# A change to a kernel

A Trainium2 kernel in raw Bass. Each change is traced through the code before it is run; then its result is given, and at the end why.

## The inputs

From the reference program:

~~~python
D_MODEL = 1024
BATCH = 1
SEQ = 256
DEPTH = 2
N_A_LAYERS = DEPTH // 2
N_B_LAYERS = DEPTH - N_A_LAYERS
CHUNK = 128
GMLP_WIDTH = 2 * D_MODEL
GMLP_GROUPS = 16
GMLP_GROUP_DIM = GMLP_WIDTH // GMLP_GROUPS
N_HEADS = 16
HEAD_DIM = D_MODEL // N_HEADS
Q_BLOCK = 128
FFN_HIDDEN = -(-8 * D_MODEL // (3 * 256)) * 256
EPS = 1e-6
CHUNK_2 = 64
HEAD_DIM_2 = 64
ROPE_THETA = 10000.0
D_FF = 2816
DSA_Q_BLOCK = 32
A_HEADS = D_MODEL // (4 * HEAD_DIM_2)
A_VDIM = 2 * HEAD_DIM_2
B_HEADS = D_MODEL // (2 * HEAD_DIM_2)
IDX_HEADS = 8
IDX_DIM = 32
TOPK_MAX = 256
C_HEADS = D_MODEL // HEAD_DIM_2
C_LEFT_CHUNKS = 8
MAX_REL = 256
REL_TABLE = MAX_REL + CHUNK_2
MIX_WIDTH = A_HEADS * A_VDIM + B_HEADS * HEAD_DIM_2
EVEN_SIZES = (2 * A_HEADS * HEAD_DIM_2, 2 * A_HEADS * HEAD_DIM_2, A_HEADS * A_VDIM,
              B_HEADS * HEAD_DIM_2, B_HEADS * HEAD_DIM_2, B_HEADS * HEAD_DIM_2,
              IDX_HEADS * IDX_DIM, IDX_DIM, IDX_HEADS)
EVEN_PROJ = sum(EVEN_SIZES)
def setup_inputs(seed=0):
    out = dict(first_inputs(seed))
    for name, value in second_inputs(seed + 1).items():
        if name != "x":
            out[name + "_2"] = value
    return out
def setup_inputs(seed=0):
    import zlib
    import numpy as np
    out = dict(_drawn_inputs(seed))
    spreads = {}
    factors = {'a_b_in': 5.176,
     'a_ln_g': 4.747,
     'a_ln_b': 52.954,
     'kv_ada_b': 2.995,
     'k_norm_g': 4.038,
     'b_q_norm_g': 3.518,
     'even_subln_2': 60.931,
     'odd_rel_bias_2': 5.204,
     'norm_g_2': 2.816}
    for name, (base, spread) in spreads.items():
        noise = np.random.default_rng([zlib.crc32(name.encode()), seed]).standard_normal(out[name].shape)
        drawn = base * np.exp(spread * noise) if base else spread * noise
        out[name] = __import__('jax').numpy.asarray(drawn.astype(out[name].dtype))
    for name, factor in factors.items():
        out[name] = (out[name] * factor).astype(out[name].dtype)
    return out
~~~

## The kernel

This version passes the check below. Parts that the changes do not touch are left out, as marked.

~~~python
from contextlib import ExitStack
import numpy as np
import concourse.bass as bass
from concourse import mybir
F32 = mybir.dt.float32
F32R = mybir.dt.float32r
ALU = mybir.AluOpType
ACT = mybir.ActivationFunctionType
AX_X = mybir.AxisListType.X
D = 1024
T = 256
F = 2816
# ... lines 13 to 17 left out
NRAW, NW = 7, 4
# ... lines 19 to 22 left out
    def add(name, src, lead, kt, groups, first=0):
        out.append((name, kt, [[(src, lead, g)] if isinstance(g, list) else g for g in groups], first))
# ... lines 25 to 71 left out
    out, at = [], 0
# ... lines 73 to 77 left out
def stream():
    main = []
    for name, kt, groups, first in projections():
        for gi, parts in enumerate(groups, first):
            parts = list(parts)
            for k0, k in k_pieces(kt) if width(parts) > 128 else [(0, kt)]:
                main.append(("mm", parts, k0, k, width(parts), (name, gi)))
    def piece(src, lead, c, at):
        return ("ada", [(src, lead, cols(256 * c, 256))], 0, 8, 256, at + c)
    ada = [piece("ada_w", (0,), c, 0) for c in range(24)]
    ada += [piece("kv_ada_w", (), c, 48) for c in range(8)]
# ... lines 89 to 95 stand in the diff
        for (a0, b0), (a1, b1) in zip(marks, marks[1:]):
            if a0 <= i < a1 and given < b0 + -(-(i + 1 - a0) * (b1 - b0) // (a1 - a0)):
                items.append(ada.pop(0))
                given += 1
    assert not ada
    items.append(("rows", [("x", (0,), cols(0, 1024))], 0, 2, 1024, "x"))
    items += [("rows", [("norm_g_2", (l,), cols(0, 1024))], 0, 1, 48, ("gains", l)) for l in range(2)]
    out, off = [], 0
    for kind, parts, k0, k, n, tag in items:
        out.append((kind, off, parts, k0, k, n, tag))
        off += 128 * k * n
# ... lines 107 to 120 left out
def constants():
# ... lines 122 to 128 left out
    def rope(d):
        inv = np.float32(10000.0) ** (-np.arange(0, d, 2, dtype=np.float32) / np.float32(d))
        ang = np.arange(T, dtype=np.float32)[None, :] * inv.astype(np.float32)[:, None]
        rows = p % (d // 2)
# ... lines 133 to 149 left out
NORMS = {"a_out": dict(hv=1, early=True, halve=False), "dn0": dict(hv=2, early=True, halve=False),
# ... lines 151 to 159 left out
        self.sem, self.n, self.at = sem, 0, {}
# ... lines 161 to 171 left out
    def wait_ge(self, signal, key):
        v = signal.value(key, self.counting)
        if v > self.seen.get(id(signal), 0):
            self.seen[id(signal)] = v
            self.e.wait_ge(signal.sem, v)
    def then_inc(self, ins, signal, key):
        signal.n += 1
        signal.at[key] = signal.n
        ins.then_inc(signal.sem, 1)
class Ring:
    def __init__(self, bufs):
        self.bufs, self.turn, self.place, self.ends, self.before = bufs, 0, {}, {}, {}
# ... lines 184 to 187 left out
        before = self.before[key] = self.ends.get(i)
        self.ends[i] = end
        return self.bufs[i], before
    def of(self, key):
        return self.bufs[self.place.get(key, 0)]
# ... lines 193 to 196 left out
def build(nc, c_d, w_d, col_d, cst_d, x_d, row_d, bs_d, ws_d, rel_d, out_d):
    ctx = ExitStack()
    with ctx:
# ... lines 200 to 207 left out
        at = [0]
# ... lines 209 to 224 left out
        hh = sb("hh", [128, 8, T], F32R)
# ... lines 226 to 253 left out
        xs = place("xs", [128, 2, D], F32, side)
        junk = [place(f"junk{i}", [128, 512], F32, side + 8192 + 2048 * i) for i in range(2)]
        out_t = place("out_t", [128, 8, T], F32, side)
        hf = place("hf", [128, 8, 128], F32, side + 12288)
# ... lines 258 to 306 left out
        PRE = {"a_out": ("pre_ffn_g", 0, 4, 3), "dn0": ("kv_norm_g", 0, 13, 12), "q": ("pre_mix_g", 1, 7, 6),
               "o": ("pre_ffn_g", 1, 10, 9)}
        DER = {key: n for n, key in enumerate(["first", "a_out", "dn0", "q", "o"] + [("row", n) for n in ("a_out", "dn0", "o", "dn1")])}
        def inputs_of(name):
            if name in PRE:
                return der[:, DER[name], :], modcols(PRE[name][3])
            return pcols("norm_g", PLAIN[name]), None
        PLAIN = {"dn1": 0, "dn2": 2, "even_out": 4, "dn3": 6, "dn4": 8, "odd_out": 10}
        STAT, OVER = {"y": 0, "x": 4}, {"y": 8, "x": 9}
        RY, RX = OVER["y"], OVER["x"]
        def sums(name, m, o):
            return ss[:, list(NORMS).index(name), m, o:o + 1]
# ... lines 319 to 335 left out
        pairs = Ring([Pair(0), Pair(1), Pair(2)])
        fillp = Ring([Pair(0)])
        misc = Ring([bank[6], bank[7]])
# ... lines 339 to 345 left out
        of_group = {}
# ... lines 347 to 353 left out
        s_wh, s_wl, s_ada = signal("weight_hi"), signal("weight_lo"), signal("ada_taken")
        s_mm, s_stat, s_aux = signal("weights_multiplied"), signal("squares_summed"), signal("side_matmuls")
        s_sc, s_tr, s_pv = signal("scores"), signal("turned"), signal("values")
        s_hi, s_lo = signal("x_hi"), signal("x_lo")
        s_cact, s_sq, s_root, s_bias = signal("cact"), signal("squares"), signal("root"), signal("half_sums")
        s_gate, s_sideact = signal("gate"), signal("side_act")
        s_exp, s_pt = signal("exp"), signal("turned_copied")
        s_rs, s_mod, s_x, s_y = signal("rs"), signal("mod"), signal("x_new"), signal("y_scaled")
# ... lines 362 to 364 left out
        for name, gi in of_group:
# ... lines 366 to 428 left out
                    pass
            later.clear()
        FOX_NEEDS = [(16, 0, "second"), (16, 5, "own")]
        EVEN_NEEDS = [(8, 0, "b")]
        ODD_NEEDS = [(16, 0, "second"), (16, 5, "own")]
        def fox_rate(i):
            return i % 5 < 4
        def even_rate(i):
            return 3 if i < 9 else 1
        def odd_rate(i):
            return 1
# ... lines 440 to 446 stand in the diff
        def tensor_program(e):
            q = Queue(e)
            def mm(out, lhsT, rhs, start, stop):
                return e.matmul(out, lhsT, rhs, start=start, stop=stop, skip_group_check=True)
            def weights(j):
                kind, off, parts, k0, kt, n, tag = items[pieces[j]]
                w_h = wh[j % NW][:, 0:kt * n].rearrange("p (k n) -> p k n", k=kt)
                w_l = low[pieces[j] % NRAW][:, 0:kt * n].rearrange("p (k n) -> p k n", k=kt)
                return w_h, w_l, k0, kt, n
            def group(name, gi, src, end, ring=pairs, between=None):
                js = of_group[(name, gi)]
                pair, before = ring.begin((name, gi), end)
                hi, lo, key = src
                for j in js:
                    if between and j == js[1]:
                        between()
                    w_h, w_l, k0, kt, n = weights(j)
# ... lines 464 to 467 left out
                    def ready(s, k):
                        for half in range(2):
                            q.wait_ge(s, key(k0 + k, half))
                    if before and j == js[0]:
                        q.wait_ge(*before)
                    q.wait_ge(s_wh, j)
                    if j == js[-1]:
                        for m in range(nm):
                            for k in range(kt):
# ... lines 477 to 480 left out
                                q.wait_ge(s_wl, j)
                                ins = product(m, k, w_l, hi, False, k == kt - 1)
                            if m == nm - 1:
                                q.then_inc(ins, s_mm, (name, gi, "end"))
                                s_mm.at["piece", j] = s_mm.n
                            yield
                    else:
                        for k in range(kt):
# ... lines 489 to 491 left out
                            q.wait_ge(s_wl, j)
# ... lines 493 to 497 left out
                            if k == kt - 1:
                                q.then_inc(ins, s_mm, ("piece", j))
                            yield
            def row_products(name, gi, j, k, m, src, ring):
                js = of_group[(name, gi)]
                hi, lo, key = src
                w_h, w_l, k0, kt, n = weights(j)
                out = ring.of((name, gi)).rows[:, m, 0:n]
                at = k0 + k
                cols_ = slice(128 * m, 128 * m + 128)
                q.wait_ge(s_wh, j)
                q.wait_ge(s_hi, key(at, m))
                mm(out, hi[:, at, cols_], w_h[:, k, :], j == js[0] and k == 0, False)
                q.wait_ge(s_wl, j)
                mm(out, hi[:, at, cols_], w_l[:, k, :], False, False)
                q.wait_ge(s_lo, key(at, m))
                last = j == js[-1] and k == kt - 1
                ins = mm(out, lo[:, at, cols_], w_h[:, k, :], False, last)
                if last:
                    q.then_inc(ins, s_mm, (name, gi, m))
                    if m == 1:
# ... lines 519 to 524 stand in the diff
                    q.wait_ge(*before)
            def row_group(name, gi, src, end, ring=pairs, between=None, upto=None):
                js = of_group[(name, gi)]
                row_begin(name, gi, end, ring)
                for j in js[:upto]:
                    if between and j == js[1]:
                        between()
                    kt = items[pieces[j]][4]
                    if j == js[-1]:
                        for m in range(2):
                            for k in range(kt):
                                row_products(name, gi, j, k, m, src, ring)
                            yield
                    else:
                        for k in range(kt):
# ... lines 540 to 547 left out
            def rows(*args, **kw):
                run(row_group(*args, **kw))
            def tile_by_tile(name, gi, js, src, at=()):
                at = dict(at)
                n = 0
                for m in range(2):
                    for j in js:
                        for k in range(items[pieces[j]][4]):
                            for work in at.pop(n, ()):
                                work()
                            row_products(name, gi, j, k, m, src, pairs)
                            n += 1
                for step in sorted(at):
                    for work in at[step]:
                        work()
            def h(v):
                return hh, hl, lambda k, m: ("h", v, k, m)
            def hid(v):
                return hidh, hidl, lambda k, m: ("hid", v, k // 4, m)
            def stats(name):
                b, before = misc.begin(("stat", name), (s_root, name))
                q.wait_ge(s_set, "ones")
                for i in range(8):
                    q.wait_ge(s_sq, (name, i))
                    sq = ta.of(("sq", name, i // 4))[:, i % 4, :]
                    q.then_inc(mm(b[:, 0:T], ones, sq, i == 0, i == 7), s_stat, (name, i))
            def turn_h(hv, m, c, src, ready):
# ... lines 575 to 581 left out
                q.then_inc(ins, s_aux, ("hT", hv, m, c))
            def turning(name, m, c):
                def work():
                    o = NORMS[name]
                    if o["early"]:
                        turn_h(o["hv"], m, c, xs, (s_x, ("xs", name, m, c)))
                    else:
                        turn_h(o["hv"] or 14, m, c, x, (s_x, (name, m, c)))
                return work
            def tail(name, src):
                js = of_group[(name, 1)][-2:]
                n = sum(items[pieces[j]][4] for j in js)
                first, then = (2 * n, 2 * n + 1) if NORMS[name]["early"] else (n + 5, n + 6)
                tile_by_tile(name, 1, js, src, {first: [turning(name, 0, 0)], then: [turning(name, 0, 1)]})
# ... lines 596 to 603 stand in the diff
                tail(name, src)
            def gain_row(name):
                for c in range(2):
                    b, before = misc.begin(("row", name, c), (s_sideact, ("row", name, c)))
                    if before:
                        q.wait_ge(*before)
                    q.wait_ge(s_side, ("diagonal", name))
                    dg = tb.of(("row", name))[:, :, :].rearrange("p a (b t) -> p (a b) t", b=2)
                    for i in range(4):
                        ins = mm(b[:, 128 * i:128 * i + 128], ones, dg[:, 4 * c + i, :], i == 0, True)
                    q.then_inc(ins, s_aux, ("row", name, c))
            def rs_row(name):
                b, before = misc.begin(("rs", name), (s_side, ("rs", name)))
# ... lines 617 to 621 left out
                q.then_inc(ins, s_aux, ("rs", name))
            def turn_hid(f, i):
                s = tb.of(("hid", f, i))[:, :, :].rearrange("p (a b) t -> p a (b t)", a=2)
                for m in range(2):
# ... lines 626 to 631 left out
                    q.then_inc(ins, s_aux, ("hidT", f, i, m))
# ... lines 633 to 649 left out
            def small_tiles(key, ring, lhsT, rhs, of, end):
                for n in range(2):
# ... lines 652 to 659 left out
                    q.then_inc(ins, s_aux, (key, n))
# ... lines 661 to 723 left out
            def even_fill():
# ... lines 725 to 733 left out
                for n in range(2):
# ... lines 735 to 739 left out
                    q.then_inc(ins, s_aux, ("oa", n))
# ... lines 741 to 846 left out
            for qb in (1, 0):
                nk = 128 * (qb + 1)
                for jj in (0, 1):
                    used = [pairs.begin(("ix", qb, jj, n), (s_sideact, ("rl", qb, 4 * jj + 2 * n + 1))) for n in range(2)]
                    for j in range(4):
# ... lines 852 to 855 left out
                        q.then_inc(ins, s_aux, ("ix", qb, 4 * jj + j))
# ... lines 857 to 890 left out
        class Ahead:
# ... lines 892 to 924 left out
            def steps(self, name, gi, mode):
                js = of_group[(name, gi)]
                for j in js:
                    self.upto(j)
                    kt, n = items[pieces[j]][4:6]
# ... lines 930 to 934 left out
        def scalar_program(e):
            q = Queue(e)
            def make(i, part, parts):
# ... lines 938 to 943 left out
                if j >= NW:
                    q.wait_ge(s_mm, ("piece", j - NW))
                q.then_inc(e.activation(wh[j % NW][:, c], raw[i % NRAW][:, c], ACT.Copy), s_wh, (j, part))
# ... lines 947 to 956 left out
            def first_root():
# ... lines 958 to 960 left out
                q.then_inc(e.activation(root[:, :], b[:, 0:T], ACT.Sqrt, bias=eps[:, 0:1], scale=1.0 / D), s_root, "x0")
            def first_h(tiles):
                for m in tiles:
                    s = tb.of(("h", 0, m - m % 2))
                    q.wait_ge(s_y, ("h", 0, m))
                    q.then_inc(e.activation(hh[:, m, :], s[:, m % 4, :], ACT.Identity, bias=modcols(0)[:, m:m + 1]), s_hi, ("h", 0, m, 1))
                    s_hi.at["h", 0, m, 0] = s_hi.n
            def half_square(key, src, m, half):
                name, which = key
                o = STAT[which] + half
                q.then_inc(e.activation(junk[half][:, :], src, ACT.Square, accum_out=sums(name, m, o)), s_sq, (*key, m, half))
            def half_bias(key, m):
                name, which = key
                halved = which == "y" and NORMS[name]["halve"]
                q.wait_ge(s_set, "eps")
                q.wait_ge(s_sq, (*key, m, 0))
                o = STAT[which]
                q.then_inc(e.activation(sums(name, m, o + 2), sums(name, m, o), ACT.Identity, bias=(eps4 if halved else eps)[:, 0:1],
                                        scale=(4.0 if halved else 1.0) / D), s_bias, (*key, m))
            def root_of(key, m):
                name, which = key
                halved = which == "y" and NORMS[name]["halve"]
                o = STAT[which]
                q.wait_ge(s_bias, (*key, m))
                q.wait_ge(s_sq, (*key, m, 1))
                q.then_inc(e.activation(sums(name, m, o + 3), sums(name, m, o + 1), ACT.Sqrt, bias=sums(name, m, o + 2),
                                        scale=(4.0 if halved else 1.0) / D), s_root, (*key, m))
            def y_square(name, g, m):
                q.wait_ge(s_mm, (name, g, m))
                half_square((name, "y"), bank_of(name, g, m), m, g)
            def y_first(name):
                for m in range(2):
                    y_square(name, 0, m)
                    half_bias((name, "y"), m)
            def hi_of(hv, m, c):
                if hv == 3:
                    q.wait_ge(s_mm, (H_FREE[3], 1, m))
                    src = h3[:, m, 4 * c:4 * c + 4, :]
                else:
                    src = hf[:, 4 * c:4 * c + 4, :]
                q.wait_ge(*hf_done(hv, m, c))
# ... lines 1002 to 1034 stand in the diff
                        q.wait_ge(s_aux, ("hT", 14, m, 1))
                        q.then_inc(e.activation(out_t[:, 4:8, 128 * m:128 * m + 128],
                                                misc.of(("hT", 14, m, 1))[:, :].rearrange("p (c t) -> p c t", c=4), ACT.Copy),
                                   s_sideact, ("out", m))
            def gain_row(name, before):
                for c in range(2):
                    q.wait_ge(s_aux, ("row", name, c))
                    if before:
                        q.wait_ge(s_y, (before, 1, 1))
                    q.then_inc(e.activation(gain[:, 512 * c:512 * c + 512], misc.of(("row", name, c))[:, :], ACT.Copy),
                               s_sideact, ("row", name, c))
            def hid_hi(hv, i):
                nt = 4 if i < 5 else 2
                for m in range(2):
                    q.wait_ge(s_aux, ("hidT", hv - 1, i, m))
                    b = misc.of(("hidT", hv - 1, i, m))[:, 0:128 * nt].rearrange("p (c t) -> p c t", c=nt)
                    q.then_inc(e.activation(hidh[:, 4 * i:4 * i + nt, 128 * m:128 * m + 128], b, ACT.Copy), s_hi, ("hid", hv, i, m))
# ... lines 1052 to 1056 left out
            def ffn(f, name, before=None):
                t, dn = str(f), "dn" + str(f)
                scaled = not NORMS[name]["early"]
                for i in range(6):
# ... lines 1061 to 1071 left out
                    for m in range(2):
                        q.wait_ge(s_mm, (*gate, m))
                        kw = {}
                        if scaled:
                            q.wait_ge(s_rs, (name, "x", m))
                            kw = dict(scale=sums(name, m, RX))
                        q.then_inc(e.activation(a[:, m, 0:128 * nt], pairs.of(gate).rows[:, m, 0:128 * nt], ACT.Silu, **kw),
# ... lines 1079 to 1083 left out
            def head_squares(key, ring=pairs):
# ... lines 1085 to 1087 left out
                q.wait_ge(s_mm, (name, gi, "end"))
# ... lines 1089 to 1091 left out
            def head_roots(key, ring=misc, scale=1.0 / 64):
# ... lines 1093 to 1095 left out
                for n in range(2):
                    q.wait_ge(s_aux, (key, n))
                    b = ring.of((key, n)).rearrange("p (m t) -> p m t", m=2)
                    q.then_inc(e.activation(s[:, 2 * n:2 * n + 2, :], b, ACT.Ln, bias=eps[:, 0:1], scale=scale), s_root, (key, n))
                q.wait_ge(s_root, (key, 1))
                q.then_inc(e.activation(s[:, :, :], s[:, :, :], ACT.Exp, scale=-0.5), s_sideact, ("hn", key))
            def rope_copy(name, gi, end, ring=pairs):
# ... lines 1103 to 1105 left out
                q.wait_ge(s_mm, (name, gi, "end"))
                q.then_inc(e.activation(ta.of((key,))[:, :, :], ring.of((name, gi)).tiles, ACT.Copy), s_sq, (key,))
            def scaled_rows(key, dst, name, gi, rc, ring=pairs):
                for n in range(2):
                    q.wait_ge(s_mm, (name, gi, n))
                    q.wait_ge(s_rs, (rc, "x", n))
                    q.then_inc(e.activation(dst[:, n, :], ring.of((name, gi)).rows[:, n, :], ACT.Copy, scale=sums(rc, n, RX)),
                               s_sideact, ("v", key, n))
            def gate_sigmoid(g, ring):
                q.wait_ge(s_mm, (("gate", "gate1")[g], 0, "end"))
                q.then_inc(e.activation(gT[:, 4 * g:4 * g + 4, :], ring.of((("gate", "gate1")[g], 0)).tiles, ACT.Sigmoid),
                           s_gate, ("gate", g))
            def attention(kind, us, fill, rate, needs, split):
                later = []
                def exps(u):
                    for s in range(len(u["subs"])):
# ... lines 1122 to 1127 left out
                        q.then_inc(e.activation(pb[:, 0:nk], Sb.of(key)[:, 0:nk], ACT.Exp, scale=-1.0, bias=st[:, k, 0:1],
# ... lines 1129 to 1142 left out
            def tile_hi(hv, tile, src, ready):
                q.wait_ge(s_mm, last_mm(H_FREE[hv]))
                q.wait_ge(*ready)
                q.then_inc(e.activation(hh[:, tile, :], src, ACT.Copy), s_hi, ("h", hv, tile, 1))
# ... lines 1147 to 1158 left out
            def waiting(kind, hv, src):
# ... lines 1160 to 1232 left out
            def gelu_u(g):
# ... lines 1234 to 1238 left out
                for m in range(4):
                    ins = e.activation(a[:, m, :], pairs.of(("a_u", g)).tiles[:, m, :], ACT.Gelu_apprx_tanh,
                                       bias=colat("a_b_u", 4 * g + m))
# ... lines 1242 to 1254 left out
            def values(key, name, gi, dst):
                for m in range(2):
                    q.wait_ge(s_mm, (name, gi, m))
                    q.then_inc(e.activation(dst[:, m, :], pairs.of((name, gi)).rows[:, m, :], ACT.Copy), s_sideact, (key, m))
# ... lines 1259 to 1265 left out
            q.then_inc(e.activation(lf[1][:, :], lf[1][:, :], ACT.Exp, scale=-1.0), s_sideact, "lf_exp")
            q.wait_ge(s_sideact, "lf_exp")
            q.then_inc(e.activation(lf[1][:, :], lf[1][:, :], ACT.Ln, bias=1.0), s_sideact, "lf_ln")
# ... lines 1269 to 1286 left out
            q.wait_ge(s_aux, "lam")
            q.then_inc(e.activation(el, misc.of("lam")[:, 0:2], ACT.Exp), s_sideact, "lam")
# ... lines 1289 to 1302 left out
            for qb in (1, 0):
                nk = 128 * (qb + 1)
                for j in range(8):
# ... lines 1306 to 1308 left out
                    q.wait_ge(s_aux, ("ix", qb, j))
                    p = pairs.of(("ix", qb, j // 4, j % 4 // 2))
                    q.then_inc(e.activation(s[:, 0:nk], p.rows[:, j % 2, 0:nk], ACT.Relu), s_sideact, ("rl", qb, j))
# ... lines 1312 to 1336 left out
        def vector_program(e):
# ... lines 1338 to 1342 left out
            def make(i, part, parts):
# ... lines 1344 to 1361 left out
                q.wait_ge(s_wh, (j, part))
                q.then_inc(tt(low[i % NRAW][:, c], r[:, c], wh[j % NW][:, c], ALU.subtract), s_wl, (j, part))
                s_wl.at[j] = s_wl.n
            ahead = Ahead(make)
            def scaled(key, gains, sec, add_one):
                q.wait_ge(s_mod, ("sec", sec))
                q.wait_ge(s_ld["col"], 0)
                q.then_inc(stt(der[:, DER[key], :], modcols(sec), 1.0 if add_one else 0.0, gains, ALU.add, ALU.mult),
                           s_side, ("der", key))
            def first_h_of(j, acols, ready):
                q.wait_ge(s_rs, "x0")
# ... lines 1373 to 1376 left out
                for m in (2 * j, 2 * j + 1):
                    o = s[:, m % 4, :]
                    q.then_inc(stt(o, xT[:, m, :], acols[:, m:m + 1], rsx[:, :], ALU.mult, ALU.mult), s_y, ("h", 0, m))
                for m in (2 * j, 2 * j + 1):
                    q.wait_ge(s_hi, ("h", 0, m, 1))
                    q.then_inc(stt(hl[:, m, :], s[:, m % 4, :], modcols(0)[:, m:m + 1], hh[:, m, :], ALU.add, ALU.subtract),
                               s_lo, ("h", 0, m, 1))
                    s_lo.at["h", 0, m, 0] = s_lo.n
            def y_gain(name, g, m):
                key = ("yg", name, m)
                if g == 0:
                    _, before = tb.begin(key, (s_x, (name, m, 1)))
                    if before:
                        q.wait_ge(*before)
                if "row" in NORMS[name]:
                    q.wait_ge(s_gain, name)
                else:
                    q.wait_ge(s_sideact, ("row", name, 1))
                q.wait_ge(s_sq, (name, "y", m, g))
                q.then_inc(tt(tokens(tb.of(key))[:, 512 * g:512 * g + 512], bank_of(name, g, m), gain[:, 512 * g:512 * g + 512],
                              ALU.mult), s_y, (name, g, m))
            def y_first(name):
                for m in range(2):
                    y_gain(name, 0, m)
            def over_root(key, m):
                name, which = key
# ... lines 1403 to 1409 stand in the diff
                    k = slice(4 * c, 4 * c + 4)
                    b = misc.of(("hT", hv, m, c))[:, :].rearrange("p (c t) -> p c t", c=4)
                    o = h3[:, m, k, :] if hv == 3 else hf[:, k, :]
                    key = ("hf", hv, m, c)
                    if shift is None:
                        q.then_inc(tt(o, b, along(acols[:, k]), ALU.mult), s_y, key)
                    else:
                        q.then_inc(tt(o, b, along(acols[:, k]), ALU.mult), s_side, key)
                        q.wait_ge(s_side, key)
                        q.then_inc(tt(o, o, along(shift[:, k]), ALU.add), s_y, key)
                if hv != 3:
                    lo_parts(hv, m)
            def lo_parts(hv, m):
# ... lines 1423 to 1429 stand in the diff
                        s_lo.at["h", hv, i, m] = s_lo.n
                last_hf[0] = (s_lo, ("h", hv, 7, m))
            last_hf = [None]
            def new_x(name, m):
                over_root((name, "y"), m)
                q.wait_ge(s_rs, (name, "y", m))
                for c in range(2):
                    f = slice(512 * c, 512 * c + 512)
                    q.wait_ge(s_y, (name, c, m))
                    q.then_inc(stt(x[:, m, f], tokens(tb.of(("yg", name, m)))[:, f], sums(name, m, RY), x[:, m, f],
                                   ALU.mult, ALU.add), s_x, (name, m, c))
            def modulated(name):
                src, i, scale, shift = PRE[name]
# ... lines 1443 to 1452 stand in the diff
                    if o["hv"] is None:
                        q.wait_ge(s_aux, ("hT", 14, m, 0))
                        q.then_inc(e.tensor_copy(out_t[:, 0:4, 128 * m:128 * m + 128],
# ... lines 1456 to 1471 stand in the diff
                q.wait_ge(*before)
                q.wait_ge(s_side, ("der", ("row", name)))
                q.wait_ge(s_ld["cst"], 0)
                q.then_inc(tt(s[:, :, :].rearrange("p a (b t) -> p (a b) t", b=2), bc4(ident, 8), along(der[:, DER["row", name], :]), ALU.mult),
                           s_side, ("diagonal", name))
            def rs_diagonal(name):
                q.wait_ge(*last_hf[0])
                for m in range(2):
                    q.wait_ge(s_rs, (name, "x", m))
                    ins = e.tensor_scalar(root[:, 128 * m:128 * m + 128], ident, sums(name, m, RX), None, ALU.mult)
                q.then_inc(ins, s_side, ("rs_diagonal", name))
            def rs_row(name):
                q.wait_ge(s_aux, ("rs", name))
                q.then_inc(e.tensor_copy(rsx[:, :], misc.of(("rs", name))[:, 0:T]), s_side, ("rs", name))
            def hid_lo(hv, i):
                nt = 4 if i < 5 else 2
                for m in range(2):
                    q.wait_ge(s_hi, ("hid", hv, i, m))
                    b = misc.of(("hidT", hv - 1, i, m))[:, 0:128 * nt].rearrange("p (c t) -> p c t", c=nt)
                    f, t = slice(4 * i, 4 * i + nt), slice(128 * m, 128 * m + 128)
                    q.then_inc(tt(hidl[:, f, t], b, hidh[:, f, t], ALU.subtract), s_lo, ("hid", hv, i, m))
# ... lines 1493 to 1498 stand in the diff
                scaled = not NORMS[name]["early"]
                for i in range(6):
                    n = 512 if i < 5 else 256
                    gate = ("gu" + t, 2 * i if i < 5 else 10)
                    up = ("gu" + t, 2 * i + 1) if i < 5 else gate
                    ahead.group(*gate, between=(lambda: hid_lo(f + 1, i - 1)) if i else None)
                    if i < 5:
                        ahead.group(*up)
                    a = tokens2(ta.of(("gu", f, i)))
                    s, before = tb.begin(("hid", f, i), (s_aux, ("hidT", f, i, 1)))
                    if before:
                        q.wait_ge(*before)
                    s = tokens2(s)
                    for m in range(2):
                        q.wait_ge(s_gate, ("gu", f, i, m))
                        q.wait_ge(s_mm, (*up, m))
                        u = pairs.of(up).rows[:, m, 512 - n:512]
                        if scaled:
                            q.wait_ge(s_rs, (name, "x", m))
# ... lines 1518 to 1524 left out
            def head_scale(key, gcol, dst, ring=pairs):
                name, gi = (key[:-1], int(key[-1])) if key[:4] == "kv_k" else (key, 0)
                q.wait_ge(s_sideact, ("hn", key))
                q.then_inc(stt(dst, ring.of((name, gi)).tiles, gcol, tb.of((key,))[:, :, :], ALU.mult, ALU.mult), s_side, ("qk", key))
            def head_begin(key):
                tb.begin((key,), (s_side, ("qk", key)))
            def rope(name, gi, kind, nt, dst, scale, ring=misc):
# ... lines 1532 to 1538 left out
                q.then_inc(stt(dst, a[:, 0:nt, :], scale, bc4(rope_tab["cos" + kind], nt), ALU.mult, ALU.mult), s_side, (key, "cos"))
                for n in range(2):
                    w = min(2, nt - 2 * n)
                    q.wait_ge(s_aux, (key, n))
                    b = ring.of((key, n))[:, 0:256 * w].rearrange("p (m t) -> p m t", m=w)
                    q.then_inc(stt(s[:, 2 * n:2 * n + w, :], b, scale, bc4(rope_tab["sin" + kind], w), ALU.mult, ALU.mult),
# ... lines 1545 to 1547 left out
            def attention(kind, us, fill, rate, needs, mask, split):
# ... lines 1549 to 1566 left out
                def normalise(u):
# ... lines 1568 to 1576 left out
                    else:
# ... lines 1578 to 1580 left out
                        q.then_inc(e.tensor_scalar(p1[:, 0:nk], p1[:, 0:nk], st[:, ks[1], 2:3], nlam, ALU.mult, ALU.mult),
# ... lines 1582 to 1591 left out
            def lo_of(hv, tile, src):
                q.wait_ge(s_hi, ("h", hv, tile, 1))
                q.then_inc(tt(hl[:, tile, :], src, hh[:, tile, :], ALU.subtract), s_lo, ("h", hv, tile, 1))
                s_lo.at["h", hv, tile, 0] = s_lo.n
            def split_fox(u):
# ... lines 1597 to 1600 left out
                q.then_inc(tt(gT[:, tile, :], o_r.of(("fox", "o", tile))[:, 0:T], gT[:, tile, :], ALU.mult), s_side, ("fox", "o", tile))
# ... lines 1602 to 1689 left out
            def odd_q(g, ring):
                q.wait_ge(s_mm, ("oq", g, "end"))
                q.wait_ge(s_side, ("rs", "dn4"))
                q.then_inc(stt(oq[:, 4 * g:4 * g + 4, :], ring.of(("oq", g)).tiles, 0.125, bc4(rsx[:, :]), ALU.mult, ALU.mult),
                           s_side, ("oq", g))
            def odd_k(g, ring):
                q.wait_ge(s_mm, ("ok", g, "end"))
                q.then_inc(tt(ok[:, 4 * g:4 * g + 4, :], ring.of(("ok", g)).tiles, bc4(rsx[:, :]), ALU.mult), s_side, ("ok", g))
# ... lines 1698 to 1715 left out
            q.then_inc(e.reciprocal(rsx[:, :], root[:, :]), s_rs, "x0")
# ... lines 1717 to 1719 left out
            def first_h(j):
# ... lines 1721 to 1723 left out
                q.then_inc(stt(der[:, 0, c], modcols(1)[:, c], 1.0, pcols("pre_mix_g", 0)[:, c], ALU.add, ALU.mult), s_side, ("der0", j))
# ... lines 1725 to 1732 left out
            def spatial_bias(g):
                q.wait_ge(s_ld["bs"], 0)
                for n in range(2 * g, 2 * g + 2):
                    q.wait_ge(s_aux, ("bias", n))
# ... lines 1737 to 1740 left out
                    q.then_inc(ins, s_side, ("bias", n))
            for g in range(4):
# ... lines 1743 to 1747 left out
                q.wait_ge(s_mm, ("a_v", g, "end"))
                q.then_inc(tt(s[:, :, :].rearrange("p (a b) t -> p a (b t)", a=2), pairs.of(("a_v", g)).rows,
                              bc4(binr[:, 512 * g:512 * g + 512], 2), ALU.add), s_side, ("a_v", g))
                if g == 0:
                    q.wait_ge(s_ld["ws"], 0)
                    q.wait_ge(s_ld["cst"], 0)
                    q.then_inc(tt(wsT[:, :, :], wsT[:, :, :], bc4(tri[:, :], 16), ALU.mult), s_side, "tri")
# ... lines 1755 to 1764 left out
            for a in range(2):
                q.then_inc(e.tensor_scalar(v[:, a, :], v[:, a, :], mv[:, a, 0:1], rstd[:, a:a + 1], ALU.subtract, ALU.mult),
# ... lines 1767 to 1769 left out
            q.wait_ge(s_side, ("bias", 3))
            for n in range(4):
                q.wait_ge(s_aux, ("sp", n))
# ... lines 1773 to 1778 left out
            for g in range(4):
# ... lines 1780 to 1785 left out
                q.then_inc(tt(s[:, :, :], ta.of(("a_u", g))[:, :, :], spt[:, 4 * g:4 * g + 4, :], ALU.mult), s_prod, ("hid0", g))
                q.wait_ge(s_hi, ("hid", 0, g, 0))
                q.then_inc(tt(hidl[:, 4 * g:4 * g + 4, :], s[:, :, :], hidh[:, 4 * g:4 * g + 4, :], ALU.subtract), s_lo, ("hid", 0, g, 0))
# ... lines 1789 to 1798 left out
            q.wait_ge(s_mm, ("kv_f", 0, "end"))
            q.then_inc(e.tensor_scalar(lf[0][:, :], pairs.of(("kv_f", 0)).tiles[:, 0, :], colat("b_f"), None, ALU.add), s_side, "lf")
# ... lines 1801 to 1804 left out
            q.then_inc(e.tensor_tensor_scan(dT[:, :], ones[:, 0:1].to_broadcast([128, T]), lf[2][:, :], 0.0, ALU.mult, ALU.add),
# ... lines 1806 to 1812 left out
            q.then_inc(e.tensor_scalar(qg, colat("q_norm"), 0.125, None, ALU.mult), s_side, "qg")
# ... lines 1814 to 1824 left out
            lo_parts(3, 0)
            k_scale(1)
            lo_parts(3, 1)
            ahead.group("q", 0)
            head_begin("q")
            ahead.group("gate", 0, between=lambda: head_scale("q", qg, qT[:, 0:4, :]))
            diagonal("o", pcols("post_mix_g", 1), 8)
            fill = Fill(fox_fill())
            attention("fox", units("fox"), fill, fox_rate, FOX_NEEDS, lambda u: (cmask("causal", u["qb"]), []), split_fox)
            fill.finish()
            lp = col[0:64, COL["lam"]:COL["lam"] + 4].rearrange("p (a b) -> p a b", b=2)
            q.then_inc(tt(prod, lp[:, :, 0], lp[:, :, 1], ALU.mult), s_side, "prod")
            q.then_inc(e.tensor_scalar(sub8, colat("subln"), 1.0 - LAMBDA_INIT, None, ALU.mult), s_side, "sub8")
# ... lines 1838 to 1843 stand in the diff
            boundary("dn1")
            ffn(2, "dn1")
            boundary("dn2")
            rs_diagonal("dn2")
            ahead.group("av", 0)
            rs_row("dn2")
            q.wait_ge(s_side, ("rs", "dn2"))
            for name in ("cos32", "sin32", "cos64", "sin64"):
                q.then_inc(tt(rope_tab[name], C(name), rsx[:, :], ALU.mult), s_side, ("tab", name))
            ahead.group("idx", 0)
            def idx_rest():
                rope("idx", 0, "32", 3, ix[:, :, :], 1.0)
                q.wait_ge(s_aux, "iw")
                for n in range(2):
                    q.then_inc(e.tensor_scalar(iw[:, n, :], misc.of("iw")[:, 128 * n:128 * n + 8], sums("dn2", n, RX), 0.0625,
# ... lines 1859 to 1910 left out
        def sync_program(e):
# ... lines 1912 to 1915 left out
            for i, (kind, off, parts, k0, kt, n, tag) in enumerate(items):
                if i >= NRAW:
                    q.wait_ge(*taken(i - NRAW))
                src = w_d[off:off + 128 * kt * n].rearrange("(p f) -> p f", p=128)
                e.dma_start(raw[i % NRAW][:, 0:kt * n], src).then_inc(s_raw[i % NRAW].sem, 16)
            ov_d = out_d.rearrange("(k p) t -> p k t", p=128)
            for m in range(2):
                t = slice(128 * m, 128 * m + 128)
                q.wait_ge(s_y, ("hf", 14, m, 0))
# ... lines 1925 to 1928 left out
        def pool_program(e):
# ... lines 1930 to 1942 left out
            def gain_row(name, before):
                q.wait_ge(s_y, (before, 1, 1))
# ... lines 1945 to 1952 left out
            q.wait_ge(s_mm, last_mm("dn4"))
# ... lines 1954 to 1960 left out
        s_out.at = {"all": 64}
        s_gain.at = {name: 16 * (n + 1) for n, name in enumerate(name for name in NORMS if "row" in NORMS[name])}
# ... lines 1963 to 1987 left out
    for kind, off, parts, k0, kt, n, tag in items:
        blocks = []
        for src, lead, g in parts:
# ... lines 1991 to 2045 left out
~~~

## The check

Each version is built for the chip and then run in the instruction-level simulator with its race detector on. The run must end, and the outputs must be finite and agree with the reference within bounds. A version can fail by a data race, a semaphore race, a deadlock, NaN or inf, wrong values, a read of memory that it has not written, or a refusal by the build. The simulator fills memory that was never written with NaN and refuses most reads of bytes that still belong to an earlier tile.

## Change 1, to the kernel above

~~~diff
--- before.py
+++ after.py
@@ -89,7 +89,7 @@
     ada += [piece("ada_w", (1,), c, 24) for c in range(24)]
     items = [ada[4], ada[0], ada[5], ada[1], main[0], ada[6], ada[2], ada[7], ada[3], main[1]]
     ada, main = ada[8:], main[2:]
-    marks = [(0, 0), (4, 0), (22, 12), (56, 32), (74, 44), (100, 48)]
+    marks = [(0, 0), (4, 0), (18, 12), (26, 12), (52, 32), (60, 32), (73, 44), (82, 44), (92, 48)]
     given = 0
     for i, m in enumerate(main):
         items.append(m)
@@ -440,7 +440,9 @@
         def hf_done(hv, m, c):
             if hv == 14 and c:
                 return s_sideact, ("out", m)
-            return (s_sideact if hv in (1, 2, 5) and c else s_y), ("hf", hv, m, c)
+            if hv in (1, 2, 5) and c:
+                return s_hi, ("h", hv, 7, m)
+            return s_y, ("hf", hv, m, c)
         def bank_of(name, g, m):
             ring = fillp if g == 0 and name in ("o", "even_out", "odd_out") else pairs
             return ring.of((name, g)).rows[:, m, :]
@@ -519,6 +521,31 @@
                         s_mm.at["piece", j] = s_mm.at[name, gi, "end"] = s_mm.n
                 elif m == 1 and k == kt - 1:
                     q.then_inc(ins, s_mm, ("piece", j))
+            def first_rows(name, gi, m, src):
+                js = of_group[(name, gi)]
+                hi, lo, key = src
+                cols_ = slice(128 * m, 128 * m + 128)
+                for j in js:
+                    w_h, w_l, k0, kt, n = weights(j)
+                    out = pairs.of((name, gi)).rows[:, m, 0:n]
+                    for k in range(kt):
+                        q.wait_ge(s_wh, j)
+                        q.wait_ge(s_hi, key(k0 + k, m))
+                        mm(out, hi[:, k0 + k, cols_], w_h[:, k, :], j == js[0] and k == 0, False)
+                        q.wait_ge(s_wl, j)
+                        ins = mm(out, hi[:, k0 + k, cols_], w_l[:, k, :], False, False)
+                for j in js:
+                    w_h, w_l, k0, kt, n = weights(j)
+                    out = pairs.of((name, gi)).rows[:, m, 0:n]
+                    for k in range(kt):
+                        q.wait_ge(s_lo, key(k0 + k, m))
+                        ins = mm(out, lo[:, k0 + k, cols_], w_h[:, k, :], False, j == js[-1] and k == kt - 1)
+                    if j == js[-1]:
+                        q.then_inc(ins, s_mm, (name, gi, m))
+                        if m == 1:
+                            s_mm.at["piece", j] = s_mm.at[name, gi, "end"] = s_mm.n
+                    elif m == 1:
+                        q.then_inc(ins, s_mm, ("piece", j))
             def row_begin(name, gi, end, ring=pairs):
                 pair, before = ring.begin((name, gi), end)
                 if before:
@@ -596,8 +623,14 @@
             def head(name, to, gi, end):
                 row_begin(to, gi, end)
                 both = [turning(name, 1, c) for c in range(2)]
-                tile_by_tile(to, gi, of_group[(to, gi)], h(NORMS[name]["hv"]),
-                             {8: both} if NORMS[name]["early"] else {5: both[:1], 6: both[1:]})
+                src = h(NORMS[name]["hv"])
+                if NORMS[name]["early"]:
+                    first_rows(to, gi, 0, src)
+                    for work in both:
+                        work()
+                    first_rows(to, gi, 1, src)
+                else:
+                    tile_by_tile(to, gi, of_group[(to, gi)], src, {5: both[:1], 6: both[1:]})
             def out_groups(name, src, after_first=None):
                 rows(name, 0, src, (s_y, (name, 0, 1)), between=after_first)
                 rows(name, 1, src, (s_y, (name, 1, 1)), upto=-2)
@@ -1002,33 +1035,45 @@
                 q.then_inc(e.activation(hh[:, 4 * c:4 * c + 4, 128 * m:128 * m + 128], src, ACT.Copy), s_hi, ("h", hv, 4 * c, m))
                 for k in range(4 * c, 4 * c + 4):
                     s_hi.at["h", hv, k, m] = s_hi.n
-            def shifted(name, hv, m):
-                q.wait_ge(s_aux, ("hT", hv, m, 1))
+            def shifted_hi(name, m, c):
+                hv = NORMS[name]["hv"]
+                q.wait_ge(s_aux, ("hT", hv, m, c))
                 acols, shift = inputs_of(name)
                 q.wait_ge(s_side, ("der", name))
-                if hf_taken[0]:
-                    q.wait_ge(*hf_taken[0])
-                b = misc.of(("hT", hv, m, 1))
+                if c:
+                    q.wait_ge(s_y, ("hf", hv, m, c))
+                b = misc.of(("hT", hv, m, c))
                 for i in range(4):
-                    k = 4 + i
-                    ins = e.activation(hf[:, k, :], b[:, 128 * i:128 * i + 128], ACT.Identity, bias=shift[:, k:k + 1], scale=acols[:, k:k + 1])
-                q.then_inc(ins, s_sideact, ("hf", hv, m, 1))
-                hf_taken[0] = (s_lo, ("h", hv, 7, m))
-            hf_taken = [None]
+                    k = 4 * c + i
+                    q.then_inc(e.activation(hh[:, k, 128 * m:128 * m + 128], b[:, 128 * i:128 * i + 128], ACT.Identity,
+                                            bias=shift[:, k:k + 1], scale=acols[:, k:k + 1]), s_hi, ("h", hv, k, m))
+            def x_squares(name, m):
+                for c in range(2):
+                    q.wait_ge(s_x, (name, m, c))
+                    half_square((name, "x"), x[:, m, 512 * c:512 * c + 512], m, c)
+                    if c == 0:
+                        half_bias((name, "x"), m)
+                root_of((name, "x"), m)
+            def early_boundary(name):
+                y_square(name, 1, 0)
+                root_of((name, "y"), 0)
+                x_squares(name, 0)
+                y_square(name, 1, 1)
+                shifted_hi(name, 0, 0)
+                root_of((name, "y"), 1)
+                shifted_hi(name, 0, 1)
+                x_squares(name, 1)
+                for c in range(2):
+                    shifted_hi(name, 1, c)
             def boundary(name):
+                if NORMS[name]["early"]:
+                    return early_boundary(name)
                 hv = NORMS[name]["hv"]
                 for m in range(2):
                     y_square(name, 1, m)
                     root_of((name, "y"), m)
                     if hv is not None:
-                        for c in range(2):
-                            q.wait_ge(s_x, (name, m, c))
-                            half_square((name, "x"), x[:, m, 512 * c:512 * c + 512], m, c)
-                            if c == 0:
-                                half_bias((name, "x"), m)
-                        root_of((name, "x"), m)
-                        if NORMS[name]["early"]:
-                            shifted(name, hv, m)
+                        x_squares(name, m)
                         for c in range(2):
                             hi_of(hv, m, c)
                     else:
@@ -1403,7 +1448,7 @@
                 q.wait_ge(s_root, (*key, m))
                 q.then_inc(e.reciprocal(sums(name, m, OVER[which]), sums(name, m, STAT[which] + 3)), s_rs, (*key, m))
             def h_parts(hv, m, acols, shift):
-                for c in range(1 if hv in (1, 2, 5) else 2):
+                for c in range(2):
                     q.wait_ge(s_aux, ("hT", hv, m, c))
                     if c == 0 and hv != 3 and last_hf[0]:
                         q.wait_ge(*last_hf[0])
@@ -1423,7 +1468,7 @@
                 for c in range(2):
                     k = slice(4 * c, 4 * c + 4)
                     o = h3[:, m, k, :] if hv == 3 else hf[:, k, :]
-                    q.wait_ge(s_hi, ("h", hv, 4 * c, m))
+                    q.wait_ge(s_hi, ("h", hv, 4 * c + 3, m))
                     t = slice(128 * m, 128 * m + 128)
                     q.then_inc(tt(hl[:, k, t], o, hh[:, k, t], ALU.subtract), s_lo, ("h", hv, 4 * c, m))
                     for i in range(4 * c, 4 * c + 4):
@@ -1443,10 +1488,46 @@
                 scaled(name, pcols(src, i), scale, True)
                 q.wait_ge(s_side, ("der", name))
                 q.wait_ge(s_mod, ("sec", shift))
+            def scaled_x(name, m):
+                over_root((name, "x"), m)
+                q.wait_ge(s_rs, (name, "x", m))
+                for c in range(2):
+                    f = slice(512 * c, 512 * c + 512)
+                    q.then_inc(e.tensor_scalar(xs[:, m, f], x[:, m, f], sums(name, m, RX), None, ALU.mult), s_x, ("xs", name, m, c))
+            def shifted(name, m, c):
+                hv = NORMS[name]["hv"]
+                q.wait_ge(s_aux, ("hT", hv, m, c))
+                if last_hf[0]:
+                    q.wait_ge(*last_hf[0])
+                if c == 0:
+                    q.wait_ge(s_hi, ("h", hv, 3, m))
+                acols, shift = inputs_of(name)
+                b = misc.of(("hT", hv, m, c))
+                for i in range(4):
+                    k = 4 * c + i
+                    ins = e.tensor_scalar(hf[:, k, :], b[:, 128 * i:128 * i + 128], acols[:, k:k + 1], shift[:, k:k + 1], ALU.mult, ALU.add)
+                q.then_inc(ins, s_y, ("hf", hv, m, c))
+            def early_boundary(name):
+                hv = NORMS[name]["hv"]
+                y_gain(name, 1, 0)
+                new_x(name, 0)
+                scaled_x(name, 0)
+                shifted(name, 0, 1)
+                y_gain(name, 1, 1)
+                shifted(name, 0, 0)
+                new_x(name, 1)
+                for c in range(2):
+                    q.wait_ge(s_y, ("hf", hv, 0, c))
+                lo_parts(hv, 0)
+                scaled_x(name, 1)
+                shifted(name, 1, 1)
+                shifted(name, 1, 0)
+                q.wait_ge(s_y, ("hf", hv, 1, 0))
+                lo_parts(hv, 1)
             def boundary(name):
                 o = NORMS[name]
-                if name in PRE:
-                    modulated(name)
+                if o["early"]:
+                    return early_boundary(name)
                 for m in range(2):
                     y_gain(name, 1, m)
                     new_x(name, m)
@@ -1456,16 +1537,8 @@
                                                  misc.of(("hT", 14, m, 0))[:, :].rearrange("p (c t) -> p c t", c=4)),
                                    s_y, ("hf", 14, m, 0))
                         continue
-                    if o["early"]:
-                        over_root((name, "x"), m)
-                        q.wait_ge(s_rs, (name, "x", m))
-                        for c in range(2):
-                            f = slice(512 * c, 512 * c + 512)
-                            q.then_inc(e.tensor_scalar(xs[:, m, f], x[:, m, f], sums(name, m, RX), None, ALU.mult),
-                                       s_x, ("xs", name, m, c))
                     h_parts(o["hv"], m, *inputs_of(name))
-                    if not o["early"]:
-                        over_root((name, "x"), m)
+                    over_root((name, "x"), m)
             def diagonal(name, gains, sec):
                 scaled(("row", name), gains, sec, False)
                 s, before = tb.begin(("row", name), (s_aux, ("row", name, 1)))
@@ -1493,6 +1566,8 @@
             def out_groups(name, after_first=None):
                 ahead.group(name, 0, between=after_first)
                 y_first(name)
+                if name in PRE:
+                    modulated(name)
                 ahead.tail(name)
             def ffn(f, name, gains=None, sec=None):
                 t, dn = str(f), "dn" + str(f)
@@ -1838,6 +1913,7 @@
             q.wait_ge(s_sideact, "lam")
             q.then_inc(stt(nlam, el[:, 1:2], LAMBDA_INIT, el[:, 0:1], ALU.subtract, ALU.subtract), s_side, "nlam")
             y_first("o")
+            modulated("o")
             ahead.tail("o")
             boundary("o")
             ffn(1, "o", pcols("post_ffn_g", 1), 11)
~~~

### Trace

1. Hunks in order.
- `marks`: where the 48 remaining ada pieces sit between main weight pieces (raw ring of 7, wh ring of 4).
- `hf_done`: for hv 1, 2, 5 with c=1, `s_sideact` becomes `s_hi ("h", hv, 7, m)`.
- Tensor `first_rows`: all hi products of a row tile, then all lo products; `s_mm` keys; pairs banks.
- `head`: early norms call it around the two m=1 turns.
- Scalar: `shifted` becomes `shifted_hi`, which writes `hh` directly; new `x_squares` and `early_boundary`.
- Vector `h_parts` and `lo_parts`: loop count, and the key `4 * c + 3`.
- Vector: new `scaled_x`, `shifted` and `early_boundary`; `boundary` trimmed.
- `modulated` moves ahead of the tail, in `out_groups` and before `ahead.tail("o")`.

2. Marks. After `ada[8:]` there are 24+8+24-8 = 48 pieces. The segments give 12 in 14 slots (4..17), 0 in 8, 20 in 26 (26..51), 0 in 8, 12 in 13 (60..72), 0 in 9, 4 in 10 (82..91). No segment asks for more than one piece per main piece, which is all the single `if` can give. First trips: i=4 gives ceil(12/14)=1, i=5 gives 2. At i=16 ceil(13*12/14)=12, at i=17 still 12. Last: i=89 gives 44+ceil(8*4/10)=48. `assert not ada` holds if main reaches that far; the old marks ran to 100 and reached 48 at i=93.

3. Can the earlier `modulated` wait for a section that is made only later? Four pieces make one section, in the order 2, 3, 4, 5, 12, 13, 6..11. The call for a_out needs sections 4 and 3 (12 pieces), dn0 needs 13 and 12 (24), o needs 10 and 9 (44). `k_pieces` is left out; a slot holding ada's 8*256 = 2048 columns suggests 4 k-tiles per 512-wide piece. Then a_v and a_u take 16 pieces and a_out 8, so with two removed a_out group 0 is i=14..17. The twelfth ada piece follows main 16, before the group's last piece. dn0 group 0 would be i=44..49, where 12+ceil(24*20/26)=31 pieces are given, above 24. For o, 32+ceil(12*12/13)=44 is reached at i=71; the o pieces would begin near 73. Every demand is met before its group 0 ends.

4. Do other sections come too late? Section 5 needs 16 given. The old spacing reached that at i=27, the new at i=29, still in the first part of gu0. Its diagonal call inside `ffn` is in left-out lines. Section 8 needs 36 given before attention; near i=68 the new spacing gives 32+ceil(9*12/13)=41, as the old did. Section 11 moves from 93 to 89. Only section 5 moves later, by two slots; no printed line breaks it.

5. PSUM ownership of a turned bank. Scalar and vector both read each `("hT", hv, m, c)` bank, and the Trainium skill's PSUM page makes even two simultaneous reads a collision. For c=0, scalar waits `s_aux` and reads, posting `s_hi` four times; vector waits `s_hi ("h", hv, 3, m)` before reading. For c=1, vector reads first and posts `s_y ("hf", hv, m, 1)`; scalar executes `if c: q.wait_ge(s_y, ("hf", hv, m, c))`. The last reader is vector for c=0 and scalar's k=7 for c=1. `hf_done` returns exactly those two signals. The `turn_h` begin lines are left out, but `hf_done` is the printed end signal of these banks. No overlap is found.

6. Does the crossed order deadlock? For m=0, scalar posts the y square and root; vector runs `y_gain(1,0)` and `new_x(0)`; scalar's `x_squares(0)` waits `s_x` and posts the root; vector's `scaled_x(0)` posts xs. Tensor's early tail turns at 2n and 2n+1, after all products of both tiles, so `s_mm (name, 1, 1)` is posted whatever the xs state. Scalar then runs `y_square(1,1)` and `shifted_hi(0,0)`. Vector's `shifted(0,1)` needs only `s_aux` and the old `last_hf`, so scalar's later `shifted_hi(0,1)` is released. Vector's `y_gain(1,1)` needs the square already queued before that point. `shifted(0,0)` needs scalar's first `shifted_hi`. This closes.

7. Second tile. Scalar reaches `root_of(y,1)` before `shifted_hi(0,1)`; neither needs anything after vector's `shifted(0,1)`. Vector's `new_x(1)` needs that root. `lo_parts(hv,0)` needs hi keys 3 and 7, both released. `scaled_x(1)` needs `x_squares(1)`, which needs `new_x(1)`, already issued before it. Tensor finishes `first_rows(..., 0, ...)` with m=0 hi and lo, then turns m=1. Vector `shifted(1,1)` and `shifted(1,0)` and scalar c=0 then c=1 repeat the m=0 pattern, with scalar c=0 not waiting on vector. No cycle.

8. Does `head` hold weights longer? The old placement `{8: both}` ran the turns after 8 products; with kt 4+4 that is also the end of m=0. Both pieces were already needed there. `("piece", j)` is posted for the first piece in the m=1 lo pass and for the last through `s_mm.at`. Two pieces occupy two of four wh slots. Within a tile the hi reads of both pieces precede the lo reads; `start` is set only at the first piece with k=0, on that tile's own 512-column output, and stop on the last. Every product is issued once: three per k and tile.

9. `hf` reuse. Scalar no longer writes `hf`. Vector's m=1 writes wait `last_hf[0]`, set by `lo_parts(hv,0)` to `s_lo ("h", hv, 7, 0)`. Reads in `lo_parts` follow explicit waits: both c for m=0, and for m=1 `s_y ("hf", hv, 1, 0)`, whose count is above that of `(hv,1,1)` because vector posted it second. The Trainium skill warns that the DRAIN does not make a same-engine read-after-write safe; these waits supply it. `hi_of` reads `hf` for other values, and their lo parts wait the hi key first.

10. `hh` and `hl` overwrites. `shifted_hi(0,0)` sits after `y_square(name,1,1)`, which waits `s_mm (name,1,1)`, after every product that read the earlier h. Vector's first `hl` write follows `y_gain(name,1,1)`, which waits scalar's square of the same bank. Both are covered.

11. `junk` and `x`. `x_squares(0)` writes `junk[1]`, and `root_of` waits that square before `y_square(1,1)` rewrites it. `scaled_x` reads x after `s_rs`, which traces through scalar's root and squares to `s_x`. xs spans side+0..8191, junk up to 12287, hf begins at 12288, so the three do not overlap.

12. Scalar's read of `shift`. It waits only `s_side ("der", name)`, posted before vector's wait on the shift section. However `s_aux hT` follows `s_x` xs, which vector posts after leaving `modulated`. The chain is complete.

13. Operands and keys. Vector's `tensor_scalar` takes one PSUM input and two `[P,1]` pointers that must share a dtype; `der` and `modcols` both fed the previous scalar form, and their declarations are left out. `lo_parts` uses key `4*c+3`, which `hi_of` defines in its k loop and `shifted_hi` posts itself. The hi value may differ slightly from `hf`, but lo is `hf - hh`, so their sum restores it.

14. Is `modulated` called for every early norm? o is explicit. a_out and dn0 rely on `out_groups`, whose callers are left out; the printed `if name in PRE` fits them.

15. Forecast: no fault follows from the printed lines. The riskiest access is the doubled read of each turned bank, closed by `s_hi ("h", hv, 3, m)` for c=0 and `s_y ("hf", hv, m, 1)` for c=1. The residual risk is a deadlock from ada placement in left-out lines. The version is expected to pass.

Verdict before the run: it passes the check (chance of passing: 80 in 100).

### Result

The version passed the check. It also gave the right result on a Trainium2 chip.

## Why change 1 passed

A near version failed with a data race:

~~~text
RaceCondition: Single-core race (core 0)
READ(hh_68) without proper synchronization with prior op WRITE(hh_68) which is Activation instruction #91, but this READ is only synchronized with Activation instructions through #90.
Prior Instruction I-10317 : ACT Activation out=[dt.float32r@hh_68_set+1280:[[2048, 128], [1, 128]]] in=[dt.float32@pp3_set+128:[[1024, 128], [1, 128]], dt.float32@mod_78_set+29:[[112, 128], [1, 1]], dt.float32@der_81_set+13:[[80, 128], [1, 1]], 0] func=ActivationFunctionType.Identity  update:S[s_x_hi]++1
[cut]
~~~

From that version to this one:

~~~diff
--- before.py
+++ after.py
@@ -1469,5 +1469,5 @@
                     k = slice(4 * c, 4 * c + 4)
                     o = h3[:, m, k, :] if hv == 3 else hf[:, k, :]
-                    q.wait_ge(s_hi, ("h", hv, 4 * c, m))
+                    q.wait_ge(s_hi, ("h", hv, 4 * c + 3, m))
                     t = slice(128 * m, 128 * m + 128)
                     q.then_inc(tt(hl[:, k, t], o, hh[:, k, t], ALU.subtract), s_lo, ("h", hv, 4 * c, m))
~~~

The weakest point is the low-part subtraction in `lo_parts`. One vector instruction reads four tiles, `hh[:, k, t]` with `k = slice(4 * c, 4 * c + 4)`. Scalar's new `shifted_hi` writes those tiles with four separate activations, each adding one to `s_hi`. The wait on `("h", hv, 4 * c + 3, m)` is met only after the fourth. In `hi_of` one activation writes all four tiles and all four keys hold the same count, so either key serves there.

The near version waited on key `4 * c`. Its message names the write at `hh_68_set+1280`. 1280 = 5 * 256, so that is k=5, m=0. `pp3_set+128` is i=1 of the turned bank, hence c=1. `der_81_set+13` is row 1, `a_out`, column 5. The read was covered through activation #90, likely k=4, while k=5 is #91.

The c=0 half survives the weaker key, because `shifted` waits on `("h", hv, 3, m)` before it. For c=1, vector reads the bank before scalar does, so nothing else orders the subtraction after k=5..7.

The deciding rule, that a count covers only the activations up to it, comes from the code and the message.

The trace in hindsight. Steps 7 and 13 hold the deciding wait: `lo_parts(hv,0)` "needs hi keys 3 and 7". Neither says that key `4 * c` would leave k=5..7 uncovered in the c=1 half. The trace ranked the doubled bank read higher.

Step 4 is false: "Only section 5 moves later, by two slots". Recounted, section 12 moves from i=33 to 35, section 8 from 60 to 63 and section 9 from 66 to 67. Its figure of 41 pieces at i=68 is right, and the pass settles the order in the simulator.

Step 3 guessed at `k_pieces`, step 5 rested on `turn_h`'s left-out begin, step 13 on left-out declarations and step 14 on left-out callers. The pass clears those doubts for the simulator, and the chip run gave the right result.

To carry over. When one instruction that filled several tiles is split into several on one engine that each add to the semaphore, check that what every reader of the whole range waits on covers the last one, for each half separately.
